# A change to a kernel

A Trainium2 kernel in Tile. Each change is traced through the code before it is run; then its result is given, and at the end why.

## The inputs

From the reference program:

~~~python
D_MODEL = 1024
BATCH = 1
SEQ = 2048
DEPTH = 1
GLA_HEADS = 4
GLA_DK = 64
GLA_DV = 128
GLA_QK_WIDTH = GLA_HEADS * GLA_DK
GLA_WIDTH = GLA_HEADS * GLA_DV
GATE_RANK = 16
GATE_NORMALIZER = 16.0
CHUNK = 64
CONV_WIDTH = D_MODEL // 2
CONV_GROUPS = 8
CONV_K = 3
MIX_WIDTH = GLA_WIDTH + CONV_WIDTH
D_FF = int(math.ceil(8 * D_MODEL / 3 / 256) * 256)
NORM_EPS = 1e-6
COL_Q = GLA_QK_WIDTH
COL_K = GLA_QK_WIDTH
COL_V = GLA_WIDTH
COL_G = GLA_WIDTH
COL_A = GATE_RANK
COL_CB = CONV_WIDTH
COL_CC = CONV_WIDTH
COL_CH = CONV_WIDTH
IN_COLS = COL_Q + COL_K + COL_V + COL_G + COL_A + COL_CB + COL_CC + COL_CH
kernel_name = "hymba_gla_shortconv_block"
_drawn_inputs = setup_inputs
def setup_inputs(seed: int = 0) -> dict:
    key = jax.random.key(seed)
    ks = jax.random.split(key, 16)
    f32 = jnp.float32
    n = lambda k, shape, scale: (jax.random.normal(k, shape, f32) * scale)
    return {
        "x": n(ks[0], (BATCH, SEQ, D_MODEL), 1.0),
        "norm1_g": 1.0 + n(ks[1], (DEPTH, D_MODEL), 0.02),
        "w_in": n(ks[2], (DEPTH, D_MODEL, IN_COLS), D_MODEL ** -0.5),
        "w_gate_up": n(ks[3], (DEPTH, GATE_RANK, GLA_QK_WIDTH), GATE_RANK ** -0.5),
        "b_gate": n(ks[4], (DEPTH, GLA_QK_WIDTH), 0.01),
        "gla_norm_g": 1.0 + n(ks[5], (DEPTH, GLA_DV), 0.02),
        "conv_w": n(ks[6], (DEPTH, CONV_K, CONV_WIDTH), CONV_K ** -0.5),
        "w_out": n(ks[7], (DEPTH, MIX_WIDTH, D_MODEL), MIX_WIDTH ** -0.5),
        "norm2_g": 1.0 + n(ks[8], (DEPTH, D_MODEL), 0.02),
        "w_ffn_gate": n(ks[9], (DEPTH, D_MODEL, D_FF), D_MODEL ** -0.5),
        "w_ffn_up": n(ks[10], (DEPTH, D_MODEL, D_FF), D_MODEL ** -0.5),
        "w_ffn_down": n(ks[11], (DEPTH, D_FF, D_MODEL), D_FF ** -0.5),
        "norm_f_g": 1.0 + n(ks[12], (D_MODEL,), 0.02),
    }
def setup_inputs(seed=0):
    import zlib
    import numpy as np
    out = dict(_drawn_inputs(seed))
    spreads = {}
    factors = {'b_gate': 8.0, 'gla_norm_g': 6.834, 'norm2_g': 4.98, 'norm_f_g': 2.887}
    for name, (base, spread) in spreads.items():
        noise = np.random.default_rng([zlib.crc32(name.encode()), seed]).standard_normal(out[name].shape)
        drawn = base * np.exp(spread * noise) if base else spread * noise
        out[name] = __import__('jax').numpy.asarray(drawn.astype(out[name].dtype))
    for name, factor in factors.items():
        out[name] = (out[name] * factor).astype(out[name].dtype)
    return out
~~~

## The kernel

This version passes the check below.

~~~python
from contextlib import ExitStack
from collections import deque
from itertools import chain
import concourse.bass as bass
import concourse.tile as tile
from concourse import mybir
from concourse._compat import with_exitstack
from concourse.masks import make_identity
F32 = mybir.dt.float32
F32R = mybir.dt.float32r
U32 = mybir.dt.uint32
AF = mybir.ActivationFunctionType
ALU = mybir.AluOpType
PSUM = bass.MemoryType.PSUM
DRAM = bass.MemoryType.DRAM
P = 128
D = 1024
SEQ = 2048
PB = 512
NB = SEQ // PB
KD = D // P
PT = PB // P
HEADS = 4
DFF = 2816
NF = DFF // P
GROUPS = (0, 2, 5, 8)
LAST_GROUP = GROUPS[-1]
EPS = 1e-6
PRODUCTS = [
    ("A11", "B11"), ("S1", "T1"), ("S2", "T2"), ("A12", "B21"),
    ("S3", "T3"), ("S4", "B22"), ("A22", "T4"),
]
LATER = ("B21", "T3", "B22", "T4")
C_G1, C_G2, C_GF, C_BG, C_GN, C_CW = 0, 8, 16, 24, 26, 27
N_SMALL = 39
@with_exitstack
def tile_hymba_block(ctx, tc, x, xt, win, wa, wgu, wout, wffn, wdown, wdown_first, small, out):
    nc = tc.nc
    act, dve, pool, pe = nc.scalar, nc.vector, nc.gpsimd, nc.tensor
    def pool_of(name, bufs, **kw):
        return ctx.enter_context(tc.tile_pool(name=name, bufs=bufs, **kw))
    const = pool_of("const", 1)
    opp = pool_of("opp", 28)
    rawp = pool_of("rawp", 2)
    wqp = pool_of("wqp", 4)
    tp = pool_of("tp", 9)
    tiny = pool_of("tiny", 2)
    ps = pool_of("ps", 8, space=PSUM)
    dram = pool_of("dram", 1, space=DRAM)
    mixing = ExitStack()
    mixer = mixing.enter_context(tc.tile_pool(name="mixer", bufs=1))
    mtiny = mixing.enter_context(tc.tile_pool(name="mtiny", bufs=2))
    bx = [mixing.enter_context(tc.tile_pool(name="bx", bufs=11)), None]
    ident = mixer.tile([P, P], F32, name="ident")
    make_identity(nc, ident)
    ones = const.tile([P, P], F32, name="ones")
    dve.memset(ones[:], 1.0)
    mask = mixer.tile([P, 2, P], F32, name="mask")
    dve.memset(mask[:], 1.0)
    pool.affine_select(
        out=mask[:], in_=mask[:], compare_op=ALU.is_ge, fill=0.0, base=0,
        pattern=[[0, 2], [1, P]], channel_multiplier=-1,
    )
    one_t = ones[:, 0:1]
    eps = const.tile([P, 1], F32, name="eps")
    dve.memset(eps[:], EPS)
    sml = const.tile([P, N_SMALL], F32, name="sml")
    nc.sync.dma_start(sml[:], small)
    wgu_sb = mixer.tile([P, 256], F32, name="wgu_sb")
    wa_sb = mixer.tile([P, (KD + 1) * 64], F32R, name="wa_sb")
    dve.memset(wa_sb[:, KD * 64 :].bitcast(F32), 0.0)
    scores = mixer.tile([P, HEADS, P], F32, name="scores")
    dve.memset(scores[:], 0.0)
    carry = mixer.tile([P, HEADS, P], F32, name="carry")
    dve.memset(carry[:], 0.0)
    state = [mixer.tile([P, P], F32, name=f"state{i}") for i in range(2)]
    halo = mixer.tile([P, 4, 2], F32, name="halo")
    dve.memset(halo[:], 0.0)
    def scratch(name, n):
        return [
            [dram.tile([P, PB], F32, name=f"{name}{b}_{i}") for i in range(n)] for b in range(NB)
        ]
    s_kq, s_d, s_v, s_g = scratch("sk", 4), scratch("sd", 2), scratch("sv", 4), scratch("sg", 4)
    s_x1 = scratch("sx", KD)
    s_mix = [[dram.tile([P, 2, PB], F32, name=f"sm{b}_{k}") for k in range(4)] for b in range(NB)]
    s_gla = [dram.tile([P, HEADS, 2, PB], F32, name=f"sgla{b}") for b in range(NB)]
    s_act = [
        [
            {
                n: dram.tile([P, 2, PB], F32, name=f"sa{half}_{m}_{n}")
                for n in ("B11", "B12", "B21", "B22", "T1", "T2", "T3", "T4")
            }
            for m in range(NF // 2)
        ]
        for half in range(2)
    ]
    s_h2 = {n: [dram.tile([P, PB], F32, name=f"sf{n}_{k}") for k in range(4)] for n in LATER}
    s_h2p = {
        n: [dram.tile([P, 2, PB], F32, name=f"sh{n}_{k}") for k in range(4)] for _, n in PRODUCTS
    }
    s_h1 = {
        n: [dram.tile([P, 2, PB], F32, name=f"si{n}_{k}") for k in range(4)] for _, n in PRODUCTS
    }
    s_rb = [dram.tile([P, PB], F32, name=f"srb{b}") for b in range(NB)]
    def col(c):
        return sml[:, c : c + 1]
    def bank(name="mm"):
        return ps.tile([P, PB], F32, name=name, tag="mm")
    def tt(name):
        return tp.tile([P, PB], F32, name=name, tag="t")
    def bt(name, shape=(P, PB)):
        return bx[0].tile(list(shape), F32, name=name, tag="b")
    def load(dst, src):
        return nc.sync.dma_start(dst, src)
    def store(dst, src):
        return nc.sync.dma_start(dst, src)
    last_hi, raw_loads = [], []
    def split(src, hi, lo):
        last_hi[:] = [act.activation(hi, src, AF.Copy)]
        return dve.tensor_tensor(lo, src, hi.bitcast(F32), ALU.subtract)
    def rsqrt(y, v, l, y0):
        act.activation(l, v, AF.Ln)
        act.activation(y0, l, AF.Exp, scale=-0.5)
        newton(y, v, l, y0)
    def newton(y, v, l, y0):
        dve.tensor_tensor(l, y0, y0, ALU.mult)
        dve.scalar_tensor_tensor(l, l, -0.5, v, ALU.mult, ALU.mult)
        dve.scalar_tensor_tensor(y, l, 1.5, y0, ALU.add, ALU.mult)
    def column_rstd(ssq, n, rb=None):
        rb = ssq if rb is None else rb
        tot = bank("tot")
        pe.matmul(tot[:], ones[:], ssq[:], start=True, stop=True)
        finish_rstd(rb, tot, n)
        return rb
    def finish_rstd(v, tot, n, rb=None):
        l, y0 = bt("l"), bt("y0")
        act.activation(l[:], tot[:], AF.Ln, bias=eps[:], scale=1.0 / n)
        act.activation(y0[:], l[:], AF.Exp, scale=-0.5)
        dve.tensor_scalar(v[:], tot[:], 1.0 / n, EPS, ALU.mult, ALU.add)
        newton((v if rb is None else rb)[:], v[:], l[:], y0[:])
    background = []
    pace, ahead, hurry = [0], [], []
    def step():
        while background:
            try:
                next(background[0])
                return
            except StopIteration:
                background.pop(0)
    def tick():
        pace[0] += 1
        if pace[0] % 2 == 0 or hurry:
            step()
        elif ahead and pace[0] % 4 == 1:
            next(ahead[0], None)
    def unhurried():
        hurry.clear()
        yield
    def drain_background(until=lambda: False):
        while background and not until():
            step()
    def split_op(src):
        o = opp.tile([P, 2, PB], F32R, name="op", tag="op")
        split(src, o[:, 0, :], o[:, 1, :])
        return o
    def no_operands():
        return {b: [] for _, b in PRODUCTS}
    def combine(src, g, rb, put):
        order = [kj for k in range(4) for kj in ((k, 0), (k, 1), (k + 4, 1), (k + 4, 0))]
        ahead = deque()
        def fetch():
            if order:
                k, j = order.pop(0)
                h = bt("h")
                load(h[:], src(k, j))
                ahead.append((k, j, h))
        def quad():
            k, j, h = ahead.popleft()
            fetch()
            return scaled(col(g + k), rb[j], h)
        fetch()
        fetch()
        for k in range(4):
            b11 = quad()
            put("B11", k, b11)
            yield
            b12, t1 = quad(), bt("t1")
            pool.tensor_tensor(t1[:], b12[:], b11[:], ALU.subtract)
            put("T1", k, t1)
            yield
            b22 = quad()
            pool.tensor_tensor(t1[:], b22[:], t1[:], ALU.subtract)
            put("T2", k, t1)
            yield
            pool.tensor_tensor(b12[:], b22[:], b12[:], ALU.subtract)
            put("T3", k, b12)
            yield
            b21 = quad()
            put("B21", k, b21)
            yield
            pool.tensor_tensor(t1[:], b21[:], t1[:], ALU.subtract)
            put("T4", k, t1)
            yield
            put("B22", k, b22)
            yield
    def build_first(quad, w, later):
        ops = {b: [] for _, b in PRODUCTS}
        h, o = {}, {}
        quarters = ("A11", "A12"), ("A21", "A22")
        los = []
        for j in range(2):
            for r in range(2):
                o[r, j] = bank()
            for k in range(KD):
                with ExitStack() as stack:
                    if len(los) > 1:
                        stack.enter_context(tc.issue_after(los[-2].ins))
                    h[k, j] = quad(k, j)
                x = opp.tile([P, 2, PB], F32R, name="op", tag="op")
                los.append(split(h[k, j][:], x[:, 0, :], x[:, 1, :]))
                if (j, k) == (0, 3):
                    rbs[1] = column_rstd(later, D)
                name = ("B11", "B12")[j] if k < 4 else ("B21", "B22")[j]
                ops.setdefault(name, []).append(x)
                c = slice(k % 4 * P, (k % 4 + 1) * P)
                for r in range(2):
                    q = w[quarters[r][k // 4]]
                    pe.matmul(o[r, j][:], q[:, 0, c], x[:, 0, :], start=k == 0, stop=False)
                    pe.matmul(o[r, j][:], q[:, 0, c], x[:, 1, :], start=False, stop=False)
                    pe.matmul(o[r, j][:], q[:, 1, c], x[:, 0, :], start=False, stop=k == KD - 1)
        for k in range(4):
            t1 = bt("t1")
            b11, b12, b21, b22 = h[k, 0], h[k, 1], h[k + 4, 0], h[k + 4, 1]
            for n, y, a, b in (
                ("T1", t1, b12, b11), ("T2", t1, b22, t1), ("T3", b12, b22, b12), ("T4", t1, b21, t1)
            ):
                pool.tensor_tensor(y[:], a[:], b[:], ALU.subtract)
                ops[n].append(split_op(y[:]))
        return ops, [(r, j, o[r, j], True) for j in range(2) for r in range(2)]
    def weight_quarter(src):
        n = src.shape[-1]
        h = wqp.tile([P, 2, PB], F32R, name="wq", tag="wq")[:, :, 0:n]
        split(src, h[:, 0, :], h[:, 1, :])
        return h
    def raw_weights(src):
        n = src.shape[-1]
        raw = rawp.tile([P, 4 * PB], F32, name="raw", tag="raw")[:, 0 : 4 * n]
        raw = raw.rearrange("p (a n) -> p a n", a=4)
        raw_loads.append(load(raw, src))
        return raw
    def unit_weights(src):
        raw = raw_weights(src)
        n = src.shape[-1]
        a11, a12, a22, a21 = [raw[:, i, :] for i in range(4)]
        s1 = rawp.tile([P, PB], F32, name="s1", tag="s1", bufs=1)[:, 0:n]
        w = {"A11": weight_quarter(a11)}
        pool.tensor_tensor(s1, a21, a22, ALU.add)
        pool.tensor_tensor(a21, a11, a21, ALU.subtract)
        pool.tensor_tensor(a11, s1, a11, ALU.subtract)
        w["S1"] = weight_quarter(s1)
        w["S2"] = weight_quarter(a11)
        w["A12"] = weight_quarter(a12)
        w["S3"] = weight_quarter(a21)
        pool.tensor_tensor(a12, a12, a11, ALU.subtract)
        w["S4"] = weight_quarter(a12)
        w["A22"] = weight_quarter(a22)
        return w
    def product_step(o, w, op, k, first):
        n = len(op)
        c = slice(k * P, (k + 1) * P)
        wh, wl = w[:, 0, c], w[:, 1, c]
        xh, xl = op[k][:, 0, :], op[k][:, 1, :]
        pe.matmul(o[:], wh, xh, start=first and k == 0, stop=False, skip_group_check=True)
        pe.matmul(o[:], wh, xl, start=False, stop=False, skip_group_check=True)
        return pe.matmul(o[:], wl, xh, start=False, stop=k == n - 1, skip_group_check=True)
    def unit(src, ops, into=None):
        w = unit_weights(src)
        def mul(i, o=None):
            first = o is None
            o = bank() if first else o
            n, m = PRODUCTS[i]
            for k in range(len(ops[m])):
                product_step(o, w[n], ops[m], k, first)
            tick()
            return o
        def copied(name, o, at):
            t = tt(name) if into is None else into[at]
            act.activation(t[:], o[:], AF.Copy)
            return t
        def plus(t, o):
            dve.tensor_tensor(t[:], o[:], t[:], ALU.add)
            return t
        oa = mul(0)
        c11 = copied("c11", oa, (0, 0))
        ob = mul(1)
        c22 = copied("c22", ob, (1, 1))
        mul(2, oa)
        c12 = copied("c12", oa, (0, 1))
        plus(c11, mul(3))
        mul(4, oa)
        plus(c22, oa)
        mul(5, ob)
        plus(c12, ob)
        mul(6, oa)
        if into is not None:
            copied("c21", oa, (1, 0))
        return [(0, 0, c11, False), (1, 1, c22, False), (0, 1, c12, False), (1, 0, oa, True)]
    def settled(c, in_psum):
        if not in_psum:
            return c
        s = tt("c11")
        act.activation(s[:], c[:], AF.Copy)
        return s
    last_silu = []
    def silu(c, in_psum):
        s = tt("sg") if in_psum else c
        last_silu[:] = [act.activation(s[:], c[:], AF.Silu)]
        return s
    rbs = {}
    def row_stats(b):
        ssq = mtiny.tile([P, PT, 2], F32, name="ssq", tag="ssq")
        for t in range(PT):
            for e in range(2):
                xn = bt("xn")
                r0 = b * PB + t * P
                load(xn[:], x[r0 : r0 + P, e * PB : (e + 1) * PB])
                act.activation(xn[:], xn[:], AF.Square, accum_out=ssq[:, t, e : e + 1])
            yield
        v, l, y0 = [mtiny.tile([P, PT], F32, name=n, tag=n) for n in ("msq", "rl", "ry")]
        dve.tensor_tensor(v[:], ssq[:, :, 0], ssq[:, :, 1], ALU.add)
        dve.tensor_scalar(v[:], v[:], 1.0 / D, EPS, ALU.mult, ALU.add)
        rsqrt(v[:], v[:], l[:], y0[:])
        rb_ps = bank("rb_ps")
        for t in range(PT):
            rep = mtiny.tile([P, P], F32, name="rep", tag="rep")
            dve.tensor_copy(rep[:], v[:, t : t + 1].to_broadcast([P, P]))
            pe.transpose(rb_ps[:, t * P : (t + 1) * P], rep[:], ident[:])
        rb = bt("rb2")
        act.activation(rb[:], rb_ps[:], AF.Copy)
        store(s_rb[b][:], rb[:])
    raws, first_weights, last_load = {}, {}, []
    def first_stats():
        for j in range(2):
            for k in range(KD):
                h = bt("h") if j else tt("h")
                raws[j, k] = h
                last_load[:] = [load(h[:], xt[j, :, k, :])]
            if j == 0:
                raw = raw_weights(win[0])
        ssq = [tiny.tile([P, PB], F32, name="rb2", tag="rb") for _ in range(2)]
        for j in range(2):
            for k in range(KD):
                if k == 0:
                    act.activation(ssq[j][:], raws[j, k][:], AF.Square)
                else:
                    q = opp.tile([P, 2, PB], F32, name="q", tag="op")
                    act.activation(q[:, 0, :], raws[j, k][:], AF.Square)
                    add = pool if j else dve
                    add.tensor_tensor(ssq[j][:], ssq[j][:], q[:, 0, :], ALU.add)
            if j == 0:
                rbs[0] = column_rstd(ssq[0], D)
                for n, i in (("A11", 0), ("A21", 3), ("A12", 1), ("A22", 2)):
                    first_weights[n] = weight_quarter(raw[:, i, :])
        return ssq[1]
    def scaled(g, rb, h):
        dve.scalar_tensor_tensor(h[:], h[:], g, rb[:], ALU.mult, ALU.mult)
        return h
    def gate_weights():
        raw = bt("wa", (P, KD, 32))
        load(raw[:], wa)
        w = wa_sb[:, 0 : KD * 64].rearrange("p (k e c) -> p k e c", e=2, c=32)
        split(raw[:], w[:, :, 0, :], w[:, :, 1, :])
        yield
    def build_h(later):
        def quad(k, j):
            return scaled(col(C_G1 + k), rbs[j], raws[j, k])
        return build_first(quad, first_weights, later)
    def h1_ahead():
        rb = []
        for j in range(2):
            r = tiny.tile([P, PB], F32, name="rb2", tag="rb")
            load(r[:], s_rb[2 + j][:])
            rb.append(r)
        def put(n, k, h):
            hi, lo = [bx[0].tile([P, PB], F32R, name=e, tag="b") for e in ("hi", "lo")]
            split(h[:], hi[:], lo[:])
            for e, y in enumerate((hi, lo)):
                store(s_h1[n][k][:, e, :], y[:].bitcast(F32))
        yield from combine(lambda k, j: xt[2 + j, :, k, :], C_G1, rb, put)
    def load_pairs(src):
        ops = no_operands()
        for _, n in PRODUCTS:
            ops[n] = [load_pair(p) for p in src[n]]
        return ops
    def load_pair(src):
        o = opp.tile([P, 2, PB], F32R, name="op", tag="op")
        load(o[:].bitcast(F32), src[:])
        return o
    def gate(half, ops):
        for j, names in enumerate((("B11", "B21"), ("B11", "T1", "B22"))):
            a = bank("a_ps")
            for i, n in enumerate(names):
                k0 = 4 if n in ("B21", "B22") else 0
                for k in range(4):
                    w = wa_sb[:, (k0 + k) * 64 : (k0 + k) * 64 + P]
                    for e in range(2):
                        pe.matmul(
                            a[:], w, ops[n][k][:, e, :], start=(i, k, e) == (0, 0, 0),
                            stop=i == len(names) - 1 and k == 3 and e == 1,
                            skip_group_check=True,
                        )
            a_sb = bt("a_sb")
            act.activation(a_sb[:], a[:], AF.Copy)
            yield
            yield from forget_gate(2 * half + j, a_sb)
    def forget_gate(b, a_sb):
        em, dn, el = [
            mtiny.tile([P, 2, PT], F32, name=n, tag=n, bufs=4) for n in ("em", "dn", "el")
        ]
        for i in range(2):
            z = bank("z")
            pe.matmul(
                z[:], wgu_sb[0:64, i * P : (i + 1) * P], a_sb[0:64, :], start=True, stop=True
            )
            bg = col(C_BG + i)
            t1, t2 = bt("g1"), bt("g2")
            act.activation(t1[:], z[:], AF.Abs, bias=bg)
            dve.tensor_scalar(t2[:], z[:], bg, 0.0, ALU.add, ALU.min)
            act.activation(t1[:], t1[:], AF.Exp, scale=-1.0)
            act.activation(t1[:], t1[:], AF.Ln, bias=one_t)
            dve.tensor_tensor(t2[:], t2[:], t1[:], ALU.subtract)
            for t in range(PT):
                s = slice(t * P, (t + 1) * P)
                dve.tensor_tensor_scan(t1[:, s], ones[:], t2[:, s], 0.0, ALU.mult, ALU.add)
            bs = t1.rearrange("p (a b) -> p a b", b=P)
            dd = t2.rearrange("p (a b) -> p a b", b=P)
            act.activation(em[:, i, :], bs[:, :, 63], AF.Exp, scale=1.0 / 16.0)
            dve.tensor_tensor(dd, bs, bs[:, :, 63:64].to_broadcast([P, PT, P]), ALU.subtract)
            act.activation(el[:, i, :], dd[:, :, P - 1], AF.Exp, scale=1.0 / 16.0)
            dve.tensor_tensor(dn[:, i, :], em[:, i, :], el[:, i, :], ALU.mult)
            store(s_d[b][i][:], t2[:])
            yield
        decays[b] = em, dn, el
    def in_proj(half, ops, first):
        def units():
            for u in range(12):
                with ExitStack() as stack:
                    if half == 0 and u == 1:
                        stack.enter_context(tc.issue_after(last_load[0].ins))
                    yield first if u == 0 and first else unit(win[u], ops)
        units = units()
        for dst, i0 in ((s_kq, 0), (s_kq, 2), (s_v, 0), (s_v, 2)):
            for r, j, c, p in next(units):
                store(dst[2 * half + j][i0 + r][:], settled(c, p)[:])
        for i0 in (0, 2):
            for r, j, c, p in next(units):
                store(s_g[2 * half + j][i0 + r][:], silu(c, p)[:])
        background.append(gla_half(half))
        for i0 in (0, 2):
            cc = {(r, j): settled(c, p) for r, j, c, p in next(units)}
            ch = {(r, j): c for r, j, c, _ in next(units)}
            for r in range(2):
                i = i0 + r
                for j in range(2):
                    s = tp.tile([P, PB + 2], F32, name="u", tag="t")
                    dve.tensor_tensor(s[:, 2:], ch[r, j][:], cc[r, j][:], ALU.mult)
                    dve.tensor_copy(s[:, 0:2], halo[:, i, :])
                    dve.tensor_copy(halo[:, i, :], s[:, PB : PB + 2])
                    y = cc[r, j]
                    dve.tensor_scalar(y[:], s[:, 0:PB], col(C_CW + i), None, ALU.mult)
                    for n in (1, 2):
                        dve.scalar_tensor_tensor(
                            y[:], s[:, n : n + PB], col(C_CW + 4 * n + i), y[:], ALU.mult, ALU.add
                        )
            for r, j, c, _ in next(units):
                y = cc[r, j]
                dve.tensor_tensor(y[:], c[:], y[:], ALU.mult)
                hi = tp.tile([P, PB], F32R, name="hi", tag="t")
                split(y[:], hi[:], y[:].bitcast(F32R))
                dst = s_mix[2 * half + j][i0 + r]
                store(dst[:, 0, :], hi[:].bitcast(F32))
                store(dst[:, 1, :], y[:])
    def gla_half(half):
        chunks = [(b, t) for b in (2 * half, 2 * half + 1) for t in range(PT)]
        with tc.issue_after(last_silu[0].ins):
            tables = act.preload_act_table_set("natural_log_exp_and_others")
        with tc.issue_after(tables.ins):
            nxt = gla_load(*chunks[0])
        o = None
        for n, (b, t) in enumerate(chunks):
            cur = nxt
            s = gla_scores(b, t, *cur)
            yield
            if o is not None:
                gla_finish(*chunks[n - 1], *o)
                yield
            if n + 1 < len(chunks):
                nxt = gla_load(*chunks[n + 1])
            o = gla_outputs(b, t, *s)
            yield
        gla_finish(b, t, *o)
        done.add((b, t))
        yield
    decays = {}
    done = set()
    def gla_load(b, t):
        s = slice(t * P, (t + 1) * P)
        kq, e, vt, g = [bt(n, (P, 4, P)) for n in ("kq", "ee", "vt", "gt")]
        for dst, src in ((kq, s_kq[b]), (e[:, 2:4, :], s_d[b]), (vt, s_v[b]), (g, s_g[b])):
            for i, r in enumerate(src):
                load(dst[:, i, :], r[:, s])
        act.activation(e[:, 0:2, :], e[:, 2:4, :], AF.Exp, scale=-1.0 / 16.0)
        act.activation(e[:, 2:4, :], e[:, 2:4, :], AF.Exp, scale=1.0 / 16.0)
        dve.tensor_tensor(kq[:, 0:2, :], kq[:, 0:2, :], e[:, 0:2, :], ALU.mult)
        dve.scalar_tensor_tensor(
            kq[:, 2:4, :], kq[:, 2:4, :], 0.125, e[:, 2:4, :], ALU.mult, ALU.mult
        )
        return kq, e, vt, g
    def gla_scores(b, t, kq, kt, v, g):
        sc = [ps.tile([P, 2, P], F32, name="sc", tag="mm") for _ in range(2)]
        for i in range(2):
            for e in range(2):
                r = slice(64 * e, 64 * e + 64)
                pe.matmul(sc[e][:, i, :], kq[r, i, :], kq[r, 2 + i, :], start=True, stop=True)
        smv = scores.rearrange("p (i e) c -> p e i c", e=2)
        for e in range(2):
            dve.copy_predicated(smv[:, e], mask[:].bitcast(U32), sc[e][:])
        kt_ps = ps.tile([P, 2, P], F32, name="kt_ps", tag="mm")
        for i in range(2):
            pe.transpose(kt_ps[:, i, :], kq[:, i, :], ident[:])
        v_ps = ps.tile([P, HEADS, P], F32, name="v_ps", tag="mm")
        for h in range(HEADS):
            pe.transpose(v_ps[:, h, :], v[:, h, :], ident[:])
        act.activation(kt[:, 0:2, :], kt_ps[:], AF.Copy)
        act.activation(v[:], v_ps[:], AF.Copy)
        if b or t:
            em = decays[b][0]
            for h in range(HEADS):
                i, r = h // 2, slice(64 * (h % 2), 64 * (h % 2) + 64)
                act.activation(carry[r, h, :], state[i][r, :], AF.Copy, scale=em[r, i, t : t + 1])
        return kq, kt, v, g
    def gla_outputs(b, t, kq, kt, v, g):
        first = b == 0 and t == 0
        _, dn, el = decays[b]
        o = ps.tile([P, HEADS, P], F32, name="o_ps", tag="mm")
        for h in range(HEADS):
            pe.matmul(o[:, h, :], scores[:, h, :], v[:, h, :], start=True, stop=first)
            if not first:
                pe.matmul(o[:, h, :], kq[:, 2 + h // 2, :], carry[:, h, :], start=False, stop=True)
        if b < NB - 1 or t < PT - 1:
            kv = ps.tile([P, 2, P], F32, name="kv", tag="mm")
            for i in range(2):
                for e in range(2):
                    pe.matmul(
                        kv[64 * e : 64 * e + 64, i, :], kt[:, i, 64 * e : 64 * e + 64],
                        v[:, 2 * i + e, :], start=True, stop=True,
                    )
            for i in range(2):
                last = el[:, i, t : t + 1]
                if first:
                    dve.tensor_scalar(state[i][:], kv[:, i, :], last, None, ALU.mult)
                else:
                    kvs = mtiny.tile([P, P], F32, name="kvs", tag="kvs")
                    dve.tensor_scalar(kvs[:], kv[:, i, :], last, None, ALU.mult)
                    dve.scalar_tensor_tensor(
                        state[i][:], state[i][:], dn[:, i, t : t + 1], kvs[:], ALU.mult, ALU.add
                    )
        ssq, l, y0 = [mtiny.tile([P, HEADS], F32, name=n, tag=n) for n in ("hsq", "hl", "hy")]
        sq = mtiny.tile([P, P], F32, name="sq", tag="rep")
        for h in range(HEADS):
            act.activation(sq[:], o[:, h, :], AF.Square, accum_out=ssq[:, h : h + 1])
        dve.tensor_scalar(ssq[:], ssq[:], 1.0 / P, EPS, ALU.mult, ALU.add)
        rsqrt(ssq[:], ssq[:], l[:], y0[:])
        osb = bt("osb", (P, HEADS, P))
        rs = ssq[:].rearrange("p (h c) -> p h c", c=1).to_broadcast([P, HEADS, P])
        dve.tensor_tensor(osb[:], o[:], rs, ALU.mult)
        return osb, g
    def gla_finish(b, t, osb, g):
        ot = ps.tile([P, HEADS, P], F32, name="ot", tag="mm")
        for h in range(HEADS):
            pe.transpose(ot[:, h, :], osb[:, h, :], ident[:])
        dve.scalar_tensor_tensor(osb[:], ot[:], col(C_GN), g[:], ALU.mult, ALU.mult)
        split(osb[:], g[:].bitcast(F32R), osb[:].bitcast(F32R))
        for e, y in enumerate((g, osb)):
            store(s_gla[b][:, :, e, t * P : (t + 1) * P], y[:])
    def plain_weights(src, n):
        raw = rawp.tile([P, 4, PB], F32, name="raw", tag="raw")
        load(raw[:, 0:n, :], src)
        for i in range(n):
            h = weight_quarter(raw[:, i, :])
            for k in range(4):
                yield h[:, 0, k * P : (k + 1) * P], h[:, 1, k * P : (k + 1) * P]
    def sum_squares(ssq, y, first):
        if first:
            act.activation(ssq[:], y, AF.Square)
        else:
            q = tt("q")
            act.activation(q[:], y, AF.Square)
            pool.tensor_tensor(ssq[:], ssq[:], q[:], ALU.add)
    def build_mix(half):
        def pair(b, k):
            return load_pair(s_gla[b][:, k] if k < HEADS else s_mix[b][k - HEADS])
        return [[pair(2 * half + j, k) for j in range(2)] for k in range(KD)]
    def out_proj(half, ops, ahead=None, rest=None):
        ssq = []
        ws = chain.from_iterable(plain_weights(wout[u], 4) for u in range(4))
        for d0 in range(0, KD, 2):
            o = {(e, j): bank() for e in range(2) for j in range(2)}
            for k in range(KD):
                for e in range(2):
                    wh, wl = next(ws)
                    for j in range(2):
                        m = ops[k][j]
                        pe.matmul(o[e, j][:], wh, m[:, 0, :], start=k == 0, stop=False)
                        pe.matmul(o[e, j][:], wh, m[:, 1, :], start=False, stop=False)
                    for j in range(2):
                        pe.matmul(
                            o[e, j][:], wl, ops[k][j][:, 0, :], start=False, stop=k == KD - 1
                        )
                if k == 3:
                    ys = {}
                    for e in range(2):
                        for j in range(2):
                            ys[e, j] = tt("y")
                            load(ys[e, j][:], xt[2 * half + j, :, d0 + e, :])
                if half:
                    for _ in range(1 if d0 == KD - 2 else 2):
                        next(rest if d0 == KD - 2 else ahead, None)
                tick()
            if d0 == 0:
                ssq += [
                    tiny.tile([P, PB], F32, name=f"ssx{j}", tag=f"ssx{j}", bufs=1)
                    for j in range(2)
                ]
            for e in range(2):
                for j in range(2):
                    b, dt = 2 * half + j, d0 + e
                    y = ys[e, j]
                    dve.tensor_tensor(y[:], y[:], o[e, j][:], ALU.add)
                    store(s_x1[b][dt][:], y[:])
                    sum_squares(ssq[j], y[:], dt == 0)
        return ssq
    def h2_first(ssq, ops):
        for _ in range(6):
            yield
        rb = []
        for j in range(2):
            rb.append(tiny.tile([P, PB], F32, name="rb2", tag="rb"))
            column_rstd(ssq[j], D, rb[j])
            yield
        def put(n, k, h):
            if n in LATER:
                store(s_h2[n][k][:], h[:])
            else:
                ops[n].append(split_op(h[:]))
        yield from combine(lambda k, j: s_x1[j][k][:], C_G2, rb, put)
    def h2_rest(ops):
        hs = deque()
        order = [(n, k) for n in LATER for k in range(4)]
        def fetch():
            if order:
                n, k = order.pop(0)
                h = bt("h")
                load(h[:], s_h2[n][k][:])
                hs.append((n, h))
        for _ in range(4):
            fetch()
        while hs:
            for _ in range(2):
                n, h = hs.popleft()
                ops[n].append(split_op(h[:]))
                fetch()
            yield
    def h2_ahead(ssq):
        rb = []
        for j in range(2):
            for _ in range(2):
                yield
            rb.append(column_rstd(ssq[j], D))
        def put(n, k, h):
            store_split(s_h2p[n][k], h)
        yield from combine(lambda k, j: s_x1[2 + j][k][:], C_G2, rb, put)
    def load_h2():
        ops, loads = no_operands(), raw_loads[-2]
        for _, n in PRODUCTS:
            for k in range(4):
                o = opp.tile([P, 2, PB], F32R, name="op", tag="op")
                with tc.issue_after(loads.ins):
                    load(o[:].bitcast(F32), s_h2p[n][k][:])
                ops[n].append(o)
        return ops
    def ffn_up(half, ops):
        for m in range(NF // 2):
            us = unit(wffn[2 * m], ops)
            sg = {(r, j): silu(c, p) for r, j, c, p in us}
            for r, j, c, _ in unit(wffn[2 * m + 1], ops):
                s = sg[r, j]
                dve.tensor_tensor(s[:], c[:], s[:], ALU.mult)
            b11, b12, b21, b22 = [sg[r, j] for r in range(2) for j in range(2)]
            t1, t2, t3, t4 = [bt(n) for n in ("t1", "t2", "t3", "t4")]
            for y, p, q in ((t1, b12, b11), (t2, b22, t1), (t3, b22, b12), (t4, b21, t2)):
                pool.tensor_tensor(y[:], p[:], q[:], ALU.subtract)
            values = [("B11", b11), ("B21", b21), ("B22", b22)]
            if half == 1 and m >= LAST_GROUP:
                values.append(("B12", b12))
            values += [("T1", t1), ("T2", t2), ("T3", t3), ("T4", t4)]
            background.insert(0, split_later(s_act[half][m], values))
    def split_later(dst, values):
        for n, y in values:
            store_split(dst[n], y)
            yield
    def store_split(dst, y):
        o = bx[1].tile([P, 2, PB], F32R, name="so", tag="so")
        split(y[:], o[:, 0, :], o[:, 1, :])
        store(dst[:], o[:].bitcast(F32))
    def act_op(half, m, n):
        o = opp.tile([P, 2, PB], F32R, name="op", tag="op")
        load(o[:].bitcast(F32), s_act[half][m][n][:])
        return o
    def ffn_down(half):
        y = {}
        for u, m0 in enumerate(GROUPS):
            ms = range(m0, m0 + (3 if u else 2))
            last = m0 == LAST_GROUP
            if last:
                drain_background()
            ops = {n: [act_op(half, m, n) for m in ms] for _, n in PRODUCTS}
            if last and half:
                begun = set()
                ssq = [
                    tiny.tile([P, PB], F32, name=f"ssx{j}", tag=f"ssx{j}", bufs=1) for j in range(2)
                ]
            for d0 in range(0, KD, 2):
                src = wdown[4 * u - 4 + d0 // 2] if u else wdown_first[d0 // 2]
                if u == 0:
                    for d in (d0, d0 + 1):
                        if d < KD - 1:
                            pair = opp.tile([P, 2, PB], F32, name="y", tag="op")
                        for j in range(2):
                            y[d, j] = pair[:, j, :] if d < KD - 1 else bt("y")[:]
                    unit(src, ops, {(r, j): y[d0 + r, j] for r in range(2) for j in range(2)})
                    continue
                xs = []
                if u < 3:
                    for d in (d0, d0 + 1):
                        xs.append((y[d, u - 1], bt("x1")))
                        load(xs[-1][1][:], s_x1[2 * half + u - 1][d][:])
                if last and half and d0 == KD - 2:
                    last_unit(src, ops, [act_op(half, m, "B12") for m in ms], y, ssq)
                    break
                for r, j, c, p in unit(src, ops):
                    yy = y[d0 + r, j]
                    eng = dve if p or last and half and r != j else pool
                    eng.tensor_tensor(yy, c[:], yy, ALU.add)
                    if last and half:
                        sum_squares(ssq[j], yy, j not in begun)
                        begun.add(j)
                    elif last:
                        store(s_x1[2 * half + j][d0 + r][:], yy)
                for yy, x1 in xs:
                    pool.tensor_tensor(yy, x1[:], yy, ALU.add)
        if half == 0:
            background.append(finish_later(half))
    def finish_later(half):
        for j in range(2):
            ssq = tiny.tile([P, PB], F32, name="ssx0", tag="ssx0", bufs=1)
            for d in range(KD):
                y = bt("y")
                load(y[:], s_x1[2 * half + j][d][:])
                yield
                sum_squares(ssq, y[:], d == 0)
            yield
            rb = column_rstd(ssq, D)
            for d in range(KD):
                y = bt("y")
                load(y[:], s_x1[2 * half + j][d][:])
                yield
                dve.scalar_tensor_tensor(y[:], y[:], col(C_GF + d), rb[:], ALU.mult, ALU.mult)
                store(out[2 * half + j, :, d, :], y[:])
    def last_unit(src, ops, b12, y, ssq):
        raw = raw_weights(src)
        w = [weight_quarter(raw[:, i, :]) for i in (0, 1, 3, 2)]
        columns = (ops["B11"], ops["B21"]), (b12, ops["B22"])
        with tc.issue_after(last_hi[0].ins):
            act.preload_act_table_set("natural_log_exp_and_others")
        def gain(d, j):
            act.activation(y[d, j], y[d, j], AF.Copy, scale=col(C_GF + d))
        def norm(j, q):
            tot, rb = bank("tot"), bank("rb")
            pe.matmul(tot[:], ones[:], ssq[j][:], start=True, stop=False)
            pe.matmul(tot[:], ones[:], q[:], start=False, stop=True)
            finish_rstd(ssq[j], tot, D, rb)
            act.activation(ssq[j][:], rb[:], AF.Copy)
            return rb
        def scale(j, rb):
            for d in range(KD):
                eng, by = (pool, ssq[j]) if d in (2, 5) else (dve, rb)
                eng.tensor_tensor(y[d, j], y[d, j], by[:], ALU.mult)
                store(out[2 + j, :, d, :], y[d, j])
        for d in range(KD - 2):
            for j in range(2):
                gain(d, j)
        q, rbs = {}, []
        for j in range(2):
            for r in range(2):
                o = bank()
                with ExitStack() as stack:
                    if j or r:
                        stack.enter_context(tc.issue_after(done.ins))
                    for i in range(2):
                        for k in range(len(b12)):
                            done = product_step(o, w[2 * r + i], columns[j][i], k, i == 0)
                yy = y[KD - 2 + r, j]
                dve.tensor_tensor(yy, o[:], yy, ALU.add)
                q[j] = tt("q")
                act.activation(q[j][:], yy, AF.Square)
                gain(KD - 2 + r, j)
                if not r:
                    pool.tensor_tensor(ssq[j][:], ssq[j][:], q[j][:], ALU.add)
                if j and not r:
                    rbs.append(norm(0, q[0]))
        rbs.append(norm(1, q[1]))
        for j in range(2):
            scale(j, rbs[j])
    act.preload_act_table_set("natural_log_exp_and_others")
    later = first_stats()
    load(wgu_sb[:], wgu)
    ops, first = build_h(later)
    hurry.append(True)
    background.extend(
        [gate_weights(), gate(0, ops), row_stats(2), row_stats(3), unhurried(), h1_ahead()]
    )
    in_proj(0, ops, first)
    drain_background(lambda: len(background) < 2)
    ops = load_pairs(s_h1)
    background.append(gate(1, ops))
    in_proj(1, ops, None)
    drain_background(lambda: (1, PT - 1) in done)
    ssq = out_proj(0, build_mix(0))
    drain_background(lambda: (3, PT - 1) in done)
    h2 = no_operands()
    ssq = out_proj(1, build_mix(1), h2_first(ssq, h2), h2_rest(h2))
    ahead.append(h2_ahead(ssq))
    mixing.close()
    bx[:] = [
        ctx.enter_context(tc.tile_pool(name=n, bufs=bufs, reuse_waits="tile"))
        for n, bufs in (("fx", 11), ("fo", 3))
    ]
    for half in range(2):
        ffn_up(half, load_h2() if half else h2)
        ffn_down(half)
    drain_background()
_INS = ["x", "xt", "win", "wa", "wgu", "wout", "wffn", "wdown", "wdown_first", "small"]
_OUTS = [((NB, P, KD, PB), "float32")]
def _layout(i):
    import numpy as np
    c = np.ascontiguousarray
    x = np.asarray(i["x"])[0]
    w = np.asarray(i["w_in"])[0]
    q, k, v, g, a = 0, 256, 512, 1024, 1536
    cb, cc, ch = 1552, 2064, 2576
    def tiles(m, c0):
        return m[:, c0 : c0 + P].reshape(-1, P, P)
    def unit(m, c0, c1):
        t0, t1 = tiles(m, c0), tiles(m, c1)
        quads = [t0[:4], t0[4:], t1[4:], t1[:4]]
        return np.stack(quads).transpose(2, 0, 1, 3).reshape(P, 4, PB)
    win = [unit(w, s, s + P) for s in (k, q, v, v + 256, g, g + 256)]
    for i0 in (0, 256):
        win += [unit(w, s + i0, s + i0 + P) for s in (cc, ch, cb)]
    wa = np.zeros((P, KD, 32), w.dtype)
    wa[:, :, :16] = w[:, a : a + 16].reshape(KD, P, 16).transpose(1, 0, 2)
    wgu = np.zeros((4, 32, 256), w.dtype)
    wgu[:, :16] = np.asarray(i["w_gate_up"])[0]
    wg, wu = np.asarray(i["w_ffn_gate"])[0], np.asarray(i["w_ffn_up"])[0]
    ff = []
    for m in range(NF // 2):
        ff += [unit(s, 2 * m * P, (2 * m + 1) * P) for s in (wg, wu)]
    def stream(m, n, group):
        t = np.stack([tiles(m, d * P) for d in range(KD)])
        t = t.reshape(KD // group, group, -1, P, P).transpose(0, 2, 1, 3, 4).reshape(n, 16, P, P)
        return t.transpose(0, 2, 1, 3).reshape(n, P, 4, PB)
    wd = np.asarray(i["w_ffn_down"])[0]
    def down(m0, n):
        us = []
        for d0 in range(0, KD, 2):
            t0, t1 = [tiles(wd, (d0 + e) * P)[2 * m0 : 2 * (m0 + n)] for e in range(2)]
            us.append(np.stack([t0[0::2], t0[1::2], t1[1::2], t1[0::2]]))
        return np.stack(us).transpose(0, 3, 1, 2, 4).reshape(-1, P, 4, n * P)
    small = np.concatenate(
        [
            np.asarray(i["norm1_g"])[0].reshape(8, P),
            np.asarray(i["norm2_g"])[0].reshape(8, P),
            np.asarray(i["norm_f_g"]).reshape(8, P),
            np.asarray(i["b_gate"])[0].reshape(2, P),
            np.asarray(i["gla_norm_g"])[0].reshape(1, P),
            np.asarray(i["conv_w"])[0].reshape(12, P),
        ]
    ).T
    return {
        "x": c(x),
        "xt": c(x.reshape(NB, PB, KD, P).transpose(0, 3, 2, 1)),
        "win": c(np.stack(win)),
        "wa": wa,
        "wgu": wgu.reshape(P, 256),
        "wout": c(stream(np.asarray(i["w_out"])[0], 4, 2)),
        "wffn": c(np.stack(ff)),
        "wdown": c(np.concatenate([down(m0, 3) for m0 in (2, 5, 8)])),
        "wdown_first": c(down(0, 2)),
        "small": c(small),
    }
def kernel(**inputs):
    import numpy as _np
    import concourse.bacc as _bacc
    import concourse.tile as _tile
    from concourse import mybir as _mybir
    from concourse.bass_utils import run_bass_kernel_spmd as _run
    nc = _bacc.Bacc("TRN2", target_bir_lowering=False, num_devices=1)
    given = _layout(inputs)
    arrays, args = {}, []
    for name in _INS:
        a = given[name]
        arrays[f"in_{name}_dram"] = a
        args.append(
            nc.dram_tensor(
                f"in_{name}_dram", a.shape, _mybir.dt.from_np(a.dtype), kind="ExternalInput"
            ).ap()
        )
    for i, (shape, dtype) in enumerate(_OUTS):
        dt = _mybir.dt.from_np(_np.dtype(dtype))
        args.append(nc.dram_tensor(f"out_{i}_dram", shape, dt, kind="ExternalOutput").ap())
    with _tile.TileContext(nc, schedule_with_timeline_sim=True) as tc:
        tile_hymba_block(tc, *args)
    r = _run(nc, [arrays], core_ids=[0])
    o = r.results[0]["out_0_dram"]
    return o.transpose(0, 3, 2, 1).reshape(1, SEQ, D)
~~~

## The check

Each version is built for the chip and then run in the instruction-level simulator with its race detector on. The run must end, and the outputs must be finite and agree with the reference within bounds. A version can fail by a data race, a semaphore race, a deadlock, NaN or inf, wrong values, a read of memory that it has not written, or a refusal by the build. The simulator fills memory that was never written with NaN and refuses most reads of bytes that still belong to an earlier tile. Tile gives a tile its slot at its first write; tiles of one tag take their slots in the order in which the code first writes them, while other ready work may be reordered; a deadlock over slots is found when the kernel is built.

## Change 1, to the kernel above

~~~diff
--- before.py
+++ after.py
@@ -83,6 +83,12 @@
     s_kq, s_d, s_v, s_g = scratch("sk", 4), scratch("sd", 2), scratch("sv", 4), scratch("sg", 4)
     s_x1 = scratch("sx", KD)
     s_mix = [[dram.tile([P, 2, PB], F32, name=f"sm{b}_{k}") for k in range(4)] for b in range(NB)]
+    s_val = [
+        [dram.tile([P, PB], F32, name=f"sw{b}_{k}") for k in range(KD)] for b in range(2)
+    ]
+    s_mixp = {
+        n: [dram.tile([P, 2, PB], F32, name=f"sy{n}_{k}") for k in range(4)] for _, n in PRODUCTS
+    }
     s_gla = [dram.tile([P, HEADS, 2, PB], F32, name=f"sgla{b}") for b in range(NB)]
     s_act = [
         [
@@ -139,7 +145,7 @@
         dve.tensor_scalar(v[:], tot[:], 1.0 / n, EPS, ALU.mult, ALU.add)
         newton((v if rb is None else rb)[:], v[:], l[:], y0[:])
     background = []
-    pace, ahead, hurry = [0], [], []
+    pace, ahead, hurry, often = [0], [], [], []
     def step():
         while background:
             try:
@@ -151,7 +157,7 @@
         pace[0] += 1
         if pace[0] % 2 == 0 or hurry:
             step()
-        elif ahead and pace[0] % 4 == 1:
+        elif ahead and (pace[0] % 4 == 1 or often):
             next(ahead[0], None)
     def unhurried():
         hurry.clear()
@@ -238,9 +244,12 @@
                 ops[n].append(split_op(y[:]))
         return ops, [(r, j, o[r, j], True) for j in range(2) for r in range(2)]
     def weight_quarter(src):
-        n = src.shape[-1]
+        n = src.shape[-1] if len(src.shape) == 2 else PB
         h = wqp.tile([P, 2, PB], F32R, name="wq", tag="wq")[:, :, 0:n]
-        split(src, h[:, 0, :], h[:, 1, :])
+        hi, lo = h[:, 0, :], h[:, 1, :]
+        if len(src.shape) == 3:
+            hi, lo = [y.rearrange("p (k c) -> p k c", c=P) for y in (hi, lo)]
+        split(src, hi, lo)
         return h
     def raw_weights(src):
         n = src.shape[-1]
@@ -248,11 +257,15 @@
         raw = raw.rearrange("p (a n) -> p a n", a=4)
         raw_loads.append(load(raw, src))
         return raw
-    def unit_weights(src):
+    def unit_weights(src, mixed=False):
         raw = raw_weights(src)
         n = src.shape[-1]
         a11, a12, a22, a21 = [raw[:, i, :] for i in range(4)]
         s1 = rawp.tile([P, PB], F32, name="s1", tag="s1", bufs=1)[:, 0:n]
+        if mixed:
+            tiles = raw.rearrange("p a n -> p (a n)").rearrange("p (i k e c) -> p i k e c", i=2, k=4, e=2)
+            a11, a12, a21, a22 = [tiles[:, i, :, e, :] for e in range(2) for i in range(2)]
+            s1 = s1.rearrange("p (k c) -> p k c", c=P)
         w = {"A11": weight_quarter(a11)}
         pool.tensor_tensor(s1, a21, a22, ALU.add)
         pool.tensor_tensor(a21, a11, a21, ALU.subtract)
@@ -273,8 +286,8 @@
         pe.matmul(o[:], wh, xh, start=first and k == 0, stop=False, skip_group_check=True)
         pe.matmul(o[:], wh, xl, start=False, stop=False, skip_group_check=True)
         return pe.matmul(o[:], wl, xh, start=False, stop=k == n - 1, skip_group_check=True)
-    def unit(src, ops, into=None):
-        w = unit_weights(src)
+    def unit(src, ops, into=None, mixed=False):
+        w = unit_weights(src, mixed)
         def mul(i, o=None):
             first = o is None
             o = bank() if first else o
@@ -475,6 +488,9 @@
             for r, j, c, _ in next(units):
                 y = cc[r, j]
                 dve.tensor_tensor(y[:], c[:], y[:], ALU.mult)
+                if half == 0:
+                    store(s_val[j][4 + i0 + r][:], y[:])
+                    continue
                 hi = tp.tile([P, PB], F32R, name="hi", tag="t")
                 split(y[:], hi[:], y[:].bitcast(F32R))
                 dst = s_mix[2 * half + j][i0 + r]
@@ -493,6 +509,7 @@
             yield
             if o is not None:
                 gla_finish(*chunks[n - 1], *o)
+                done.add(chunks[n - 1])
                 yield
             if n + 1 < len(chunks):
                 nxt = gla_load(*chunks[n + 1])
@@ -580,9 +597,52 @@
         for h in range(HEADS):
             pe.transpose(ot[:, h, :], osb[:, h, :], ident[:])
         dve.scalar_tensor_tensor(osb[:], ot[:], col(C_GN), g[:], ALU.mult, ALU.mult)
+        if b < 2:
+            for h in range(HEADS):
+                store(s_val[b][h][:, t * P : (t + 1) * P], osb[:, h, :])
+            return
         split(osb[:], g[:].bitcast(F32R), osb[:].bitcast(F32R))
         for e, y in enumerate((g, osb)):
             store(s_gla[b][:, :, e, t * P : (t + 1) * P], y[:])
+    def mix_ahead():
+        def put(n, k, h):
+            hi, lo = [bx[0].tile([P, PB], F32R, name=e, tag="b") for e in ("hi", "lo")]
+            split(h[:], hi[:], lo[:])
+            for e, y in enumerate((hi, lo)):
+                store(s_mixp[n][k][:, e, :], y[:].bitcast(F32))
+        def fetch(j, k):
+            h = bt("h")
+            load(h[:], s_val[j][k][:])
+            return h
+        for n, j, k0 in (("B21", 0, 4), ("B22", 1, 4), ("B11", 0, 0)):
+            while n == "B11" and (0, PT - 1) not in done:
+                yield
+            h = fetch(j, k0)
+            yield
+            for k in range(4):
+                cur = h
+                if k < 3:
+                    h = fetch(j, k0 + k + 1)
+                put(n, k, cur)
+                yield
+        while (1, PT - 1) not in done:
+            yield
+        for k in range(4):
+            b11, b12 = fetch(0, k), fetch(1, k)
+            yield
+            b22, b21, t1 = fetch(1, 4 + k), fetch(0, 4 + k), bt("t1")
+            pool.tensor_tensor(t1[:], b12[:], b11[:], ALU.subtract)
+            put("T1", k, t1)
+            yield
+            pool.tensor_tensor(t1[:], b22[:], t1[:], ALU.subtract)
+            put("T2", k, t1)
+            yield
+            pool.tensor_tensor(b12[:], b22[:], b12[:], ALU.subtract)
+            put("T3", k, b12)
+            yield
+            pool.tensor_tensor(t1[:], b21[:], t1[:], ALU.subtract)
+            put("T4", k, t1)
+            yield
     def plain_weights(src, n):
         raw = rawp.tile([P, 4, PB], F32, name="raw", tag="raw")
         load(raw[:, 0:n, :], src)
@@ -601,6 +661,20 @@
         def pair(b, k):
             return load_pair(s_gla[b][:, k] if k < HEADS else s_mix[b][k - HEADS])
         return [[pair(2 * half + j, k) for j in range(2)] for k in range(KD)]
+    def out_first(ops):
+        ssq = [tiny.tile([P, PB], F32, name=f"ssx{j}", tag=f"ssx{j}", bufs=1) for j in range(2)]
+        for d0 in range(0, KD, 2):
+            ys = {}
+            for e in range(2):
+                for j in range(2):
+                    ys[e, j] = tt("y")
+                    load(ys[e, j][:], xt[j, :, d0 + e, :])
+            for e, j, c, p in unit(wout[d0 // 2], ops, mixed=True):
+                y = ys[e, j]
+                (dve if p else pool).tensor_tensor(y[:], y[:], c[:], ALU.add)
+                store(s_x1[j][d0 + e][:], y[:])
+                sum_squares(ssq[j], y[:], d0 + e == 0)
+        return ssq
     def out_proj(half, ops, ahead=None, rest=None):
         ssq = []
         ws = chain.from_iterable(plain_weights(wout[u], 4) for u in range(4))
@@ -834,9 +908,16 @@
     drain_background(lambda: len(background) < 2)
     ops = load_pairs(s_h1)
     background.append(gate(1, ops))
+    ahead.append(mix_ahead())
+    often.append(True)
     in_proj(1, ops, None)
     drain_background(lambda: (1, PT - 1) in done)
-    ssq = out_proj(0, build_mix(0))
+    print("LEFT",len(done));z=[]
+    for _ in ahead.pop():
+        print("L")
+        pass
+    often.clear()
+    ssq = out_first(load_pairs(s_mixp))
     drain_background(lambda: (3, PT - 1) in done)
     h2 = no_operands()
     ssq = out_proj(1, build_mix(1), h2_first(ssq, h2), h2_rest(h2))
~~~

### Trace

1. The hunks, in order.
   - DRAM tiles `s_val` (2 × 8 of [P, PB]) and `s_mixp` (7 names × 4 of [P, 2, PB]).
   - List `often`; `tick` advances `ahead` on every odd tick while it is set.
   - `weight_quarter` accepts a [P, 4, P] source; `unit_weights` and `unit` take `mixed` (tags raw, s1, wq).
   - `in_proj` half 0 stores unsplit conv products to `s_val[j][4 + i0 + r]`.
   - `done.add` after each middle chunk.
   - `gla_finish` stores unsplit values to `s_val` for b < 2.
   - `mix_ahead`: tag b loads, Pool subtractions, splits and stores to `s_mixp`.
   - `out_first`: tags ssx0/ssx1, t, mm; it replaces `out_proj(0, ...)`.
   - Main: `ahead` is filled, then exhausted with prints, and `often` is cleared.

2. Does the mixed view pick the right weight tiles? `stream(w_out, 4, 2)` makes t of (4, 8, 2, P, P), so 16 tiles run as k·2 + e. The view `(i k e c)` with i=2, k=4, e=2 puts tile 4·(2i)+2k+e at i, k, e, that is input tile 4i+k, output e. The comprehension yields (e0,i0), (e0,i1), (e1,i0), (e1,i1), named a11, a12, a21, a22. These are the quadrants that `unit` in `_layout` gives under its order a11, a12, a22, a21. 4·512 = 2048 = 2·4·2·128. Settled by the arithmetic.

3. Are the new operands legal? A quarter is [P, 4, P] with step 256 between k, inside one row of `raw`. `hi` and `lo` become [P, 4, P] over 512 contiguous columns, and `s1` likewise. Partitions come from dim 0 only, and all of it is SBUF, so Pool may read it. `product_step` still slices w as [P, 2, 512] at columns k·128. No fault.

4. Does every `s_val` byte have a writer before its read? Conv: i0 in (0, 2), r in (0, 1) gives k 4..7 for j 0, 1, all traced in `in_proj(0)`, before `ahead.append(mix_ahead())`. GLA: `gla_finish` for b 0, 1 writes h 0..3 at t·128. `mix_ahead` reads B11 only once (0, 3) is in `done`, which is now added after `gla_finish(0, 3)`; it reads block 1's GLA values only after (1, 3), added after the last finish. The stores are traced first, and Tile orders the DRAM tile accesses. Closed by the two `while ... not in done` lines.

5. Are all seven `s_mixp` names filled? B21, B22 and B11 for k 0..3 in the first loop; T1, T2, T3, T4 for k 0..3 in the second. T1 = B12−B11, T2 = B22−T1, T3 = B22−B12, T4 = B21−T2, matching `combine`. The loop over `ahead.pop()` exhausts the generator before `load_pairs(s_mixp)`. The wait in it cannot spin, since the preceding drain runs until (1, 3) is in `done`. The prints act only at build time.

6. Can tag b (11 slots) lock up? In `in_proj(1)` about 23 steps of `gla_half(0)` at one per two ticks take about 46 ticks, so the second phase of `mix_ahead` overlaps `gate(1)` and then `gla_half(1)`. `mix_ahead` carries b11, b12 over a yield, then adds b22, b21, t1, hi, lo: 7. GLA carries nxt's four, plus g and osb, which `gla_finish` frees without a new b tile. 7+4 = 11. At a second `gla_load`, mix carries four (b12, b22, b21, t1), nxt takes four, and the current g stays: 9, with osb 10. Current kq, kt and v are freed by work that needs no new b tile before osb. The later hi and lo fit once g and osb are released. It is tight, but no cycle follows from the printed lines.

7. Tag t (9) in `out_first`: four ys, c11, c22, c12, and one q give 8; the next trip's ys follow the freeing of these. PSUM uses the banks `unit` already uses, oa and ob. `load_pairs` takes 28 op slots, as `in_proj(1)` did, whose products have all been traced. No cycle here.

8. Is the addition legal? `(dve if p else pool).tensor_tensor(y[:], y[:], c[:], ALU.add)`: p is true only for c21 in PSUM, which goes to the Vector engine. The Trainium skill's PSUM page says GpSimd cannot touch PSUM, and the choice respects this.

9. Does the sum of squares start correctly? `unit` returns `[(0, 0, c11, False), (1, 1, c22, False), (0, 1, c12, False), (1, 0, oa, True)]`. The flag is `d0 + e == 0`. First trip, d0 = 0:
   - (e 0, j 0): flag true, Square written into ssq[0].
   - (e 1, j 1): flag 0+1 == 0 is false, so `pool.tensor_tensor(ssq[:], ssq[:], q[:], ALU.add)` reads ssq[1].
   - (e 0, j 1): flag true, Square written over ssq[1].
   - (e 1, j 0): added to ssq[0].

10. Did anything write ssq[1] before that second item? It is a fresh tile with tag ssx1, allocated at the head of `out_first`. No memset follows. `out_proj(0)`, formerly the first user of ssx0 and ssx1, is gone from half 0, and every other user of these tags comes later. So the Pool add is the tile's first access, and reads its 512 columns on 128 partitions with no writer. `ffn_down` has the same return order and guards it with `j not in begun`; this function has no such guard. The fault stands on every schedule.

11. What follows if that read were let through? The add leaves NaN, which the third item replaces by squares of d = 0. The contribution of d = 1 for block 1 is lost. Middle trip d0 = 4: (5,1), then (4,1) add normally. Last trip d0 = 6: 7 and 6 likewise. ssq[1] thus holds 7 of 8 output tiles. `column_rstd(ssq[j], D, rb[j])` divides by 1024, so the scale is about sqrt(8/7), near 1.07, for every column of block 1. That would also give finite, wrong values.

12. Remaining place: `out_proj(1)` takes new ssx tiles. `h2_first(ssq, h2)` still gets a two-element list, and its first steps read it before the new ssx tiles are written (d0 == 0 has 8 k-trips of two steps). The form is unchanged.

13. Weighing. The weight view, `s_val` coverage and b slots hold, with the slots the only uncertain one. The certain fault is the Pool add on ssq[1] at d0 = 0, item (1, 1): a read of a tile never written, met before its consequence in the values. The forecast is a failure by an unwritten read, with wrong values the next candidate.

Verdict before the run: it reads memory that it has not written, or goes out of bounds (chance of passing: 3 in 100).

### Result

The version read memory that it had not written, or went out of bounds.

~~~text
RuntimeError: Attempt to read data for sbuf tensor ssx1_6111 (id: 849) accessed memory that's uninitialized
~~~

## Trying a fix

Steps 9 and 10 found this fault. The message's ssx1_6111 is ssq[1] in `out_first`, read by the Pool add of item (1, 1) while the flag `d0 + e == 0` is false. Each column block's first item has to start its sum.

~~~diff
--- before.py
+++ after.py
@@ -674,5 +674,5 @@
                 (dve if p else pool).tensor_tensor(y[:], y[:], c[:], ALU.add)
                 store(s_x1[j][d0 + e][:], y[:])
-                sum_squares(ssq[j], y[:], d0 + e == 0)
+                sum_squares(ssq[j], y[:], d0 == 0 and e == j)
         return ssq
     def out_proj(half, ops, ahead=None, rest=None):
~~~

In the first trip `unit` returns (0, 0), (1, 1), (0, 1), (1, 0), so `e == j` holds for exactly the first item of each j. The other two add, and later trips only add: eight squares per block. No tile or slot is added. What remains is a fault that the halted run hid: wrong values from the mixed weight view or `s_mixp`, or a race after `out_first`. The view and the operand names recount correctly, so a pass is likely. Chance of passing: 89 in 100.

The patched version passed the check.

The pass confirms that `d0 == 0 and e == j` starts each column block's sum at its first item, and the check found no second fault behind the halted run; the patched version was not run on a chip. The patch cures the fault by a flag alone, so it adds no order and gives up no part of the change. The flag rests on the order in which `unit` returns its items.

## Why change 1 failed

The deciding rule is the check's ban on reading memory that the version has not written. The accumulation needs each sum's first item to write its tile.

Before the change, `out_proj` used `dt == 0` safely, because its loops put e outside j, so both e = 0 items came first.

By the code a chip would be harmed too: whatever the stale bytes held, the overwrite drops d = 1, as step 11 works out (not run).

The trace in hindsight. The forecast before the run was right, and step 10 decided it by asking who wrote `ssq[1]` before item (1, 1). Step 9's order and step 11's 7 of 8 tiles recount correctly.

Step 6's "7+4 = 11" leaves out g and osb, because `gla_finish` frees them without a new b tile; with them the named b tiles come to 7 + 6 = 13. Its 7 is on the safe side, because b11 is last used by the first subtraction, before hi and lo are written. Its conclusion of no cycle is supported by the patched version, which keeps the same b-tile code and builds. That pass also supports the weight view and the `s_val` coverage in the simulator, and the t slots when the kernel is built.

To carry over. When an accumulation moves to a loop that visits tiles in another order, list the first item for each accumulator and check that the "first" flag is true exactly there, rather than for one fixed index.
